# A change to a kernel

A Trainium2 kernel in raw Bass. Each change is traced through the code before it is run; then its result is given, and at the end why.

## The inputs

From the reference program:

~~~python
D_MODEL = 2048
BATCH = 1
SEQ = 256
DEPTH = 1
D_MIX = D_MODEL
D_CONF = D_MIX // 2
D_SC = D_MIX - D_CONF
CONF_KERNEL = 31
SC_KERNEL = 3
D_IN_PROJ = 2 * D_CONF + 3 * D_SC
PEER_HEADS = 8
N_KEYS = 128
N_EXPERTS = N_KEYS * N_KEYS
D_KEY = 256
D_HALF = D_KEY // 2
TOPK_HALF = 16
TOPK = 16
TOKEN_BLOCK = 128
LN_EPS = 1e-5
DEEPNORM_ALPHA = (2.0 * DEPTH) ** 0.25
DEEPNORM_BETA = (8.0 * DEPTH) ** -0.25
kernel_name = 'hybrid_conformer_shortconv_peer_layer'
_drawn_inputs = setup_inputs
def setup_inputs(seed: int = 0) -> dict:
    key = jax.random.key(seed)
    ks = jax.random.split(key, 20)
    f32 = jnp.float32
    L = DEPTH
    def nrm(k, shape, scale):
        return jax.random.normal(k, shape, f32) * scale
    return {
        'x': jax.random.normal(ks[0], (BATCH, SEQ, D_MODEL), f32),
        'w_in': nrm(ks[1], (L, D_MODEL, D_IN_PROJ), D_MODEL ** -0.5),
        'b_in': nrm(ks[2], (L, D_IN_PROJ), 0.02),
        'conf_conv_w': nrm(ks[3], (L, CONF_KERNEL, D_CONF), CONF_KERNEL ** -0.5),
        'conf_conv_b': nrm(ks[4], (L, D_CONF), 0.02),
        'conf_ln_g': 1.0 + nrm(ks[5], (L, D_CONF), 0.02),
        'conf_ln_b': nrm(ks[6], (L, D_CONF), 0.02),
        'sc_conv_w': nrm(ks[7], (L, SC_KERNEL, D_SC), SC_KERNEL ** -0.5),
        'sc_conv_b': nrm(ks[8], (L, D_SC), 0.02),
        'w_out': nrm(ks[9], (L, D_MIX, D_MODEL), D_MIX ** -0.5 * DEEPNORM_BETA),
        'b_out': nrm(ks[10], (L, D_MODEL), 0.02),
        'ln1_g': 1.0 + nrm(ks[11], (L, D_MODEL), 0.02),
        'ln1_b': nrm(ks[12], (L, D_MODEL), 0.02),
        'w_q': nrm(ks[13], (L, D_MODEL, PEER_HEADS * D_KEY), D_MODEL ** -0.5),
        'sub_keys': nrm(ks[14], (L, PEER_HEADS, 2, N_KEYS, D_HALF), D_HALF ** -0.5),
        'peer_u': nrm(ks[15], (L, N_EXPERTS, D_MODEL), D_MODEL ** -0.5),
        'peer_v': nrm(ks[16], (L, N_EXPERTS, D_MODEL), DEEPNORM_BETA),
        'ln2_g': 1.0 + nrm(ks[17], (L, D_MODEL), 0.02),
        'ln2_b': nrm(ks[18], (L, D_MODEL), 0.02),
    }
def setup_inputs(seed=0):
    import zlib
    import numpy as np
    out = dict(_drawn_inputs(seed))
    spreads = {}
    factors = {'conf_ln_g': 2.901, 'conf_ln_b': 3.508, 'sc_conv_b': 2.734, 'ln2_g': 2.826, 'ln2_b': 2.842}
    for name, (base, spread) in spreads.items():
        noise = np.random.default_rng([zlib.crc32(name.encode()), seed]).standard_normal(out[name].shape)
        drawn = base * np.exp(spread * noise) if base else spread * noise
        out[name] = __import__('jax').numpy.asarray(drawn.astype(out[name].dtype))
    for name, factor in factors.items():
        out[name] = (out[name] * factor).astype(out[name].dtype)
    return out
~~~

## The kernel

This version passes the check below. Parts that the changes do not touch are left out, as marked.

~~~python
import concourse.bass as bass
from concourse import mybir
from contextlib import ExitStack
P = 128
T = 256
TB = T // P
D = 2048
KT = D // P
HALF = KT // 2
CONF_TILES = 8
SC_TILES = 8
TAPS = 31
SC_TAPS = 3
HEADS = 8
TOPK = 16
N_KEYS = 128
DCH = 512
NCH = D // DCH
GROUP = 4
GROUPS = N_KEYS // GROUP
# ... lines 21 to 36 stand in the diff
FRACTION = 0x007FFFFF
ONE = 0x3F800000
ALPHA = 2.0 ** 0.25
EPS = 1e-5
RAW = 4
# ... lines 42 to 47 left out
U_Q = U_OUT + NCH * HALF
U_UP = U_Q + 2 * 2 * HEADS
# ... lines 50 to 61 stand in the diff
    return GATE0 + GATE_STEP * m
# ... lines 63 to 73 stand in the diff
LN2_POOL = [(1, 2), (1, 3), (0, 3)]
RAW_LATE = 2
# ... lines 76 to 80 left out
    before = U_DEEP // RAW if raw_slot(u) < RAW else 0
    return before + (u - U_DEEP) // RING + 1
def raw_before(u):
    if u < U_DEEP:
        return u - RAW
# ... lines 86 to 96 stand in the diff
PC_CW = PC_B + 2 * CONF_TILES + 3 * SC_TILES
PC_CB = PC_CW + CONF_TILES * TAPS
# ... lines 99 to 103 left out
def build(nc, x_t, x_nat, w_in, w_out, w_q, u_w, v_w, params, sub_keys, b_out, ln1_g, ln1_b, ln2_g, ln2_b, out):
# ... lines 105 to 108 left out
    u32 = mybir.dt.uint32
    ALU = mybir.AluOpType
    ACT = mybir.ActivationFunctionType
    AX = mybir.AxisListType
    ds = bass.ds
    ctx = ExitStack()
    with ctx:
        def sb(name, shape, dt, where=ctx):
            return where.enter_context(nc.sbuf_tensor(name, shape, dt))
        def sem(name):
            return ctx.enter_context(nc.semaphore(name))
# ... lines 120 to 126 left out
        iota_t = sb("iota_t", [P, N_KEYS, INNER], f16)
        tab1 = sb("tab1", [P, T], f16)
# ... lines 129 to 146 stand in the diff
        early = ExitStack()
        mix_hi = sb("mix_hi", [P, KT, T], f32r, early)
# ... lines 149 to 164 left out
        iota = sb("iota", [P, P], f32, early)
        ident = sb("ident", [P, P], f32, early)
        early.close()
        route = ExitStack()
# ... lines 169 to 180 left out
        sel = sb("sel", [P, 3, TB, HEADS, TOPK], f32, route)
        ssum = sb("ssum", [P, TB, HEADS], f32, route)
        gate = sb("gate", [P, T], f32, route)
# ... lines 184 to 199 stand in the diff
        def raw_of(u):
            slot = raw_slot(u)
            return raw[:, slot, :] if slot < RAW else raw_late[:, slot - RAW, :]
        def parts_of(u):
# ... lines 204 to 232 stand in the diff
            .rearrange("p (t w e) -> p w e t", t=BATCH, w=PARTS, e=N_KEYS)
        eq = [psum[:, 2 + 2 * i:4 + 2 * i, :].rearrange("p k c -> p (k c)")
# ... lines 235 to 240 stand in the diff
            return hid[:, c, :]
        y_banks = [[bank[6], bank[7]], [bank[4], bank[5]], [bank[1], bank[3]], [bank[0], bank[2]]]
# ... lines 243 to 249 stand in the diff
        lo_done = [sem(f"lo_done{i}") for i in range(SPLIT)]
        used = sem("used")
# ... lines 252 to 288 left out
        x1_out = sem("x1_out")
        res_in = sem("res_in")
# ... lines 291 to 294 left out
        rt = sem("rt")
        rt_exp_in = sem("rt_exp_in")
        rt_exp = sem("rt_exp")
        sel_done = sem("sel_done")
        sel_tr = sem("sel_tr")
        tabs_copied = sem("tabs_copied")
        tabs_done = sem("tabs_done")
        gelu_done = sem("gelu_done")
        hid_done = sem("hid_done")
# ... lines 304 to 310 left out
        g_folded = sem("g_folded")
        chi_done = sem("chi_done")
        clo_done = sem("clo_done")
        ln2_in = sem("ln2_in")
# ... lines 315 to 318 left out
        fin = sem("fin")
# ... lines 320 to 347 stand in the diff
            engine.wait_ge(lo_done[slot], u - slot + SPLIT)
# ... lines 349 to 351 left out
        def _(sp):
            def load(u, src):
                if u >= RAW:
                    before = raw_before(u)
                    if before is None:
                        sp.wait_ge(used, USED0 + U_DOWN)
                    else:
                        wait_lo(sp, before, before)
                sp.dma_start(raw_of(u), src).then_inc(raw_in[raw_slot(u)], 16)
# ... lines 361 to 377 left out
            def stream(src, base, first, end):
                for n in range(first, end):
                    u = base + n
                    load(u, src[n])
                    for m in range(copies_by(u), copies_by(u + 1)):
                        copy_unit(m)
# ... lines 384 to 397 left out
            stream(w_q, U_Q, RAW, 2 * RAW)
            sp.wait_ge(x1_done, TB * NCH)
# ... lines 400 to 420 stand in the diff
                             res[:, b, d * DCH:(d + 1) * DCH]).then_inc(out_done, 16)
            sp.wait_ge(out_done, 16 * NCH * TB)
        @block.gpsimd
        def _(pool):
            nc.gpsimd.iota(iota[:, :], [[1, P]], base=0, channel_multiplier=0,
                           allow_small_or_imprecise_dtypes=True).then_inc(iota_done, 1)
# ... lines 427 to 429 left out
            nc.gpsimd.memset(ident[:, :], 0.0).then_inc(pool_done, 1)
# ... lines 431 to 436 stand in the diff
            def stream_rest(first, end):
                assert first % RAW == 0 and end % RAW == 0
                with pool.Fori(first // RAW, end // RAW) as i:
                    for s in range(RAW):
                        if not vector_takes(end - RAW + s):
                            pool.wait_ge(hi_done, RAW * i + s + 1)
# ... lines 443 to 489 stand in the diff
                pool.wait_ge(normed, 2 * n + 2)
                nc.gpsimd.tensor_tensor(res[:, b, sl], res[:, b, sl], ln2g[:, sl], ALU.mult).then_inc(pool_ln, 1)
                pool.wait_ge(pool_ln, n + 1)
                nc.gpsimd.tensor_tensor(res[:, b, sl], res[:, b, sl], ln2b[:, sl], ALU.add).then_inc(fin_pool, 1)
        @block.scalar
        def _(act):
            def hi(u, slot_u):
                if isinstance(u, int) and u >= U_DEEP:
                    act.wait_ge(raw_in[raw_slot(u)], 16 * raw_loads(u))
# ... lines 499 to 505 stand in the diff
            def x_hi(c):
                act.wait_ge(xt_in[c], 16)
                nc.scalar.activation(xt_hi[:, 4 * c:4 * c + 4, :], xt_raw[:, 4 * c:4 * c + 4, :],
                                     ACT.Copy).then_inc(xhi_done, 1)
# ... lines 510 to 582 left out
            for t in range(2 * HEADS):
# ... lines 584 to 590 left out
                nc.scalar.activation(q_t[t % 2][:, :], bank[4 + t % 2][:, 0:T], ACT.Copy).then_inc(qt_done, 1)
                hi(u + HLEAD + 1, u + HLEAD + 1)
            def gelu(c):
                n = gated_tokens(c)
# ... lines 595 to 605 stand in the diff
                    parts.append((bank[6 + c % 2][:, 0:n], 0, n))
# ... lines 607 to 624 stand in the diff
                    act.wait_ge(g_folded, m)
                nc.scalar.activation(gtmp[:, 0:e, :], gate_part(0, 0, e), ACT.Copy).then_inc(g_copied, 1)
            def coef_hi(g):
                act.wait_ge(g_folded, NB)
                if GROUP * (g + 1) > GATE0:
                    act.wait_ge(hid_done, GROUP * (g + 1) - GATE0)
                if g == 1:
                    act.wait_ge(used, USED0 + U_DOWN)
# ... lines 633 to 645 stand in the diff
                if c == 0:
                    scores_out(2 * HEADS - 1)
                if c == EXP_AT:
                    act.wait_ge(rt_exp_in, 1)
                    nc.scalar.activation(sel[:, 2], sel[:, 2], ACT.Exp).then_inc(rt_exp, 1)
                if c == SEL_AT:
# ... lines 652 to 689 stand in the diff
                nc.scalar.activation(rstd[:, b, :], mv[:, b, 1:2], ACT.Sqrt).then_inc(ln_std, 1)
                nc.scalar.activation(neg_mean[:, b, :], mv[:, b, 0:1], ACT.Copy, scale=-1.0).then_inc(neg_done, 1)
# ... lines 692 to 698 stand in the diff
                    act.wait_ge(normed, n_normed)
                    nc.scalar.activation(res[:, b, d * DCH:(d + 1) * DCH], res[:, b, d * DCH:(d + 1) * DCH],
                                         ACT.Copy, scale=rstd[:, b, :]).then_inc(normed, 1)
# ... lines 702 to 707 left out
        def _(dve):
            tt = nc.vector.tensor_tensor
            ts = nc.vector.tensor_scalar
            stt = nc.vector.scalar_tensor_tensor
            def lo(u, slot_u):
# ... lines 713 to 752 left out
                return chain[0]
# ... lines 754 to 760 stand in the diff
                return link(tt(x1_in(b, d), x1_in(b, d), columns(acc, b, d), ALU.add))
            def chunk_stats(b, d, added, x_in):
                dve.wait_ge(ln_chain, added)
                return link(nc.vector.bn_stats(stats[:, b, d, :], x_in(b, d)))
# ... lines 765 to 974 left out
            def matches(n):
                half, b, h = decodes[n]
# ... lines 977 to 979 left out
            for n, (half, b, h) in enumerate(decodes):
                e = eq[n % 2]
                mine = hidx_f[:, b, :, :].rearrange("p (h two) k -> p h two k", two=2)[:, h:h + H4, half, :]
# ... lines 983 to 992 left out
            dve.wait_ge(rt, R[0])
            link_rt(nc.vector.reciprocal(ssum[:, :, :], ssum[:, :, :]))
# ... lines 995 to 1000 stand in the diff
            nc.vector.tensor_single_scalar(gate_e[:, :], gate[:, :].bitcast(u32), EXPONENT,
                                           ALU.bitwise_and).then_inc(tabs_done, 1)
# ... lines 1003 to 1037 left out
            def gates_in(m):
                e = gate_tile(m)
                sl = slice(BATCH * m, BATCH * (m + 1))
# ... lines 1041 to 1043 left out
                stt(gtmp[:, 0:e, :], gate_part(1, 0, e), 1.0 / LOWER, gtmp[:, 0:e, :],
                    ALU.mult, ALU.add).then_inc(g_added, 1)
                dve.wait_ge(g_added, 2 * m + 2)
                dve.wait_ge(gelu_done, PART_OF_TILE * e)
                tt(hid[:, 0:e, sl], hid[:, 0:e, sl], gtmp[:, 0:e, :], ALU.mult).then_inc(g_folded, 1)
            def gate_tile_of(c):
                n = gated_tokens(c)
# ... lines 1051 to 1126 stand in the diff
            for c in range((U_ROUTED - LEAD - U_UP) // 2, N_KEYS):
                u = U_UP + 2 * c + LEAD
# ... lines 1129 to 1138 left out
                if u + 1 >= U_ROUTED:
                    lo(u + 1, u + 1)
                if c > GATE0 and m < NB and at == 2:
# ... lines 1142 to 1157 stand in the diff
                if u == U_DOWN:
                    gate_tile_of(N_KEYS - 1)
                if u in coef_at:
                    coef_lo(coef_at[u])
# ... lines 1162 to 1179 stand in the diff
                scale(b, d, ln2b[:, :], needs, fin, x2_in, res)
            def rstd_out():
# ... lines 1182 to 1190 stand in the diff
            inverse(1, TB + 1)
# ... lines 1192 to 1207 left out
        def _(pe):
            mm = nc.tensor.matmul
            def stationary_unit(u, slot_u, half, dst, x_ready=None):
                wait_lo(pe, u, slot_u)
                hi_w, lo_w = w_hi[slot_u % SPLIT], w_lo[slot_u % SPLIT]
                for k in range(HALF):
# ... lines 1214 to 1216 left out
                    sl = slice(k * P, (k + 1) * P)
# ... lines 1218 to 1317 left out
            pe.wait_ge(qt_done, 2 * HEADS)
            def up(c, c_ring, between=None):
                up_half(c, 0, c_ring)
                if between:
                    between()
# ... lines 1323 to 1328 stand in the diff
                                                sel[:, w, b].rearrange("p h k -> p (h k)"), ident[:, :])
                i.then_inc(sel_tr, 1)
# ... lines 1331 to 1354 left out
                    up(2 * i + r, r)
# ... lines 1356 to 1406 stand in the diff
                        u = down_unit(g, NCH - 1) + h
# ... lines 1408 to 1415 stand in the diff
def kernel(**inputs):
# ... lines 1417 to 1429 left out
    v_w = a["peer_v"][0].reshape(N_KEYS, GROUPS, 2, 2, NCH, DCH).transpose(1, 4, 2, 0, 3, 5)
# ... lines 1431 to 1452 left out
    for name, value in laid.items():
        value = _np.ascontiguousarray(value)
        arrays[f"in_{name}_dram"] = value
        args.append(nc.dram_tensor(f"in_{name}_dram", value.shape, _mybir.dt.from_np(value.dtype),
                                   kind="ExternalInput").ap())
    args.append(nc.dram_tensor("out_dram", _OUT_SHAPE[1:], _mybir.dt.float32, kind="ExternalOutput").ap())
# ... lines 1459 to 1461 left out
~~~

## The check

Each version is built for the chip and then run in the instruction-level simulator with its race detector on. The run must end, and the outputs must be finite and agree with the reference within bounds. A version can fail by a data race, a semaphore race, a deadlock, NaN or inf, wrong values, a read of memory that it has not written, or a refusal by the build. The simulator fills memory that was never written with NaN and refuses most reads of bytes that still belong to an earlier tile.

## Change 1, to the kernel above

~~~diff
--- before.py
+++ after.py
@@ -21,16 +21,15 @@
 BATCH = 8
 INNER = 2
 OUTER = BATCH // INNER
-SPARSE = 64
-TD = T - SPARSE
-NB = TD // BATCH
-HALVES = P // SPARSE
-PICKS = HEADS * TOPK // HALVES
-ROWS = 3
+JOINED = 2
+JCOLS = JOINED * DCH
+NB = T // BATCH
+PICKS = HEADS * TOPK
+ROWS = 4
 PICKS_IN = 16
-PART_OF_TILE = 6
-STAGE = 12
-STORED = 4
+PART_OF_TILE = 2
+DUMP = 16
+DUMPS = N_KEYS // DUMP
 PARTS = 2
 LOWER = 2.0 ** 11
 EXPONENT = 0x7F800000
@@ -50,12 +49,14 @@
 U_DOWN = U_UP + 2 * N_KEYS
 U_END = U_DOWN + 2 * NCH * GROUPS
 EXP_AT = 5
-SEL_AT = 13
-U_ROUTED = U_UP + 32
-GATE0 = 16
+SEL_AT = 14
+U_ROUTED = U_UP + 36
+GATE0 = 18
 GATE_STEP = 3
 COEF0_AT = 122
+DUMP_AT = 115
 LAST = 4
+LAST_ORDER = [0, 2, 1, 3]
 G_LAST = GROUPS - LAST
 U_LAST = U_DOWN + 2 * NCH * G_LAST
 def gate_tile(m):
@@ -63,11 +64,15 @@
 def gated_tokens(c):
     return BATCH * len([m for m in range(NB) if gate_tile(m) <= c])
 def coef_slot(g):
-    return g % 2 if g <= G_LAST else 2 + g - G_LAST - 1
+    return g % 2 if g <= G_LAST else 1 + g - G_LAST
 def down_unit(g, j):
     if g < G_LAST:
         return U_DOWN + 2 * NCH * g + 2 * j
-    return U_LAST + 2 * LAST * j + 2 * (g - G_LAST)
+    return U_LAST + 2 * LAST * LAST_ORDER.index(j) + 2 * (g - G_LAST)
+DOWN_ORDER = [(g, j, h) for g in range(G_LAST) for j in range(NCH) for h in range(2)] + \
+    [(g, j, h) for j in LAST_ORDER for g in range(G_LAST, GROUPS) for h in range(2)]
+def blocks_of(j):
+    return [0] if j < JOINED else [0, 1]
 X1_ORDER = [(0, 0), (0, 1), (0, 2), (1, 0), (1, 1), (0, 3), (1, 2), (1, 3)]
 X1_HALF = 5
 LN2_VECTOR = [(1, 0), (1, 1), (0, 0), (0, 1), (0, 2)]
@@ -86,11 +91,10 @@
     if u - RING >= U_DEEP:
         return u - RING
     return u - RAW if raw_slot(u) < RAW else None
-JOINED = NCH - 1
 V_UNITS = 2 * JOINED * GROUPS
 COPY0, COPY1 = 24, U_DOWN - 8
 def pick_unit(k):
-    return U_DOWN + 20 + (U_LAST - U_DOWN - 18) * k // PICKS
+    return U_DOWN + 34 + (U_LAST - U_DOWN - 22) * k // PICKS
 def acts_issued(k):
     return min(PICKS, PICKS_IN + (4 * max(0, k - ROWS + 1) + 2) // 3)
 PC_B = 0
@@ -129,18 +133,19 @@
         tab2 = sb("tab2", [P, T], f16)
         gate_p = sb("gate_p", [P, T], bf16)
         gate_t = sb("gate_t", [P, PARTS, T], f16)
-        oh1 = sb("oh1", [P, OUTER, N_KEYS, INNER], bf16)
         def coefs(name, where):
-            return [sb(f"{name}_{part}", [P, GROUP, P], f32r, where) for part in ("hi", "lo", "both")]
+            return [sb(f"{name}_{part}", [P, GROUP, T], f32r, where) for part in ("hi", "lo")]
         down0 = ExitStack()
         c_sets = [coefs("c0", down0)]
+        sp_coef = sb("sp_coef", [P, PICKS], f32, down0)
         down0.close()
+        oh1 = sb("oh1", [P, OUTER, N_KEYS, INNER], bf16)
         gtmp = sb("gtmp", [P, N_KEYS, BATCH], f32)
         oh2g = sb("oh2g", [P, OUTER, PARTS, N_KEYS, INNER], f16)
         down1 = ExitStack()
-        c_sets += [coefs(f"c{i}", down1) for i in (1, 2)]
-        rows_late = [sb("rows2", [P, D], f32, down1)]
+        c_sets += [coefs("c1", down1)]
         raw_late = sb("raw_late", [P, RAW_LATE, HALF * P], f32, down1)
+        rows = [sb(f"rows{i}", [P, JCOLS], f32, down1) for i in range(ROWS)]
         down1.close()
         xt_hi = sb("xt_hi", [P, KT, T], f32r)
         xt_lo = sb("xt_lo", [P, KT, T], f32r)
@@ -184,16 +189,18 @@
         gate_e = sb("gate_e", [P, T], u32, route)
         gate_m = sb("gate_m", [P, T], u32, route)
         gate_r = sb("gate_r", [P, T], f32, route)
+        sp_row = sb("sp_row", [P, 2, PICKS], f32, route)
         route.close()
         x1_place = ExitStack()
         sb("x1_pad", [P, 112, T], f32, x1_place)
         acc = sb("acc", [P, TB, D], f32, x1_place)
         x1_place.close()
         down2 = ExitStack()
+        picked = sb("picked", [P, JCOLS], f32, down2)
         res = sb("res", [P, TB, D], f32, down2)
         ln2g = sb("ln2g", [P, D], f32, down2)
         ln2b = sb("ln2b", [P, D], f32, down2)
-        c_sets += [coefs(f"c{i}", down2) for i in (3, 4)]
+        c_sets += [coefs(f"c{i}", down2) for i in (2, 3, 4)]
         tail_hi = [sb(f"tail_hi{i}", [P, HALF * P], f32r, down2) for i in range(SPLIT)]
         tail_lo = [sb(f"tail_lo{i}", [P, HALF * P], f32r, down2) for i in range(SPLIT)]
         down2.close()
@@ -204,29 +211,15 @@
             if isinstance(u, int) and u >= U_END - SPLIT:
                 return tail_hi[u % SPLIT], tail_lo[u % SPLIT]
             return w_hi[u % SPLIT], w_lo[u % SPLIT]
-        hid = sb("hid", [P, N_KEYS, TD], f32)
-        folds = ExitStack()
-        y_part = [[sb(f"y{i}_{part}", [P, DCH], f32r, folds) for part in ("hi", "lo")] for i in range(2)]
-        folds.close()
-        rows = [sb(f"rows{i}", [P, D], f32) for i in range(2)] + rows_late
-        stage = sb("stage", [P, STAGE, SPARSE], f32)
-        picked = sb("picked", [P, D], f32)
-        sp_sel = sb("sp_sel", [P, 3, PICKS], f32)
-        sp_row = sb("sp_row", [P, 3, PICKS], f32)
-        sp_u = sb("sp_u", [P, 3, PICKS], u32)
-        sp_f = sb("sp_f", [P, 3, PICKS], f32)
-        sp_idx = sb("sp_idx", [P, 3, PICKS], u32)
-        sp_act = sb("sp_act", [P, PICKS], f32)
-        sp_coef = sb("sp_coef", [P, PICKS], f32)
-        sp_tok = sb("sp_tok", [P, 2], f32)
-        fold_f = sp_row[:, 0:2, :].rearrange("p a k -> p (a k)")
-        fold = sb("fold", [P, P], f32r)
+        hid = sb("hid", [P, N_KEYS, T], f32)
+        sp_idx = sb("sp_idx", [P, 2, PICKS], u32)
+        sp_once = sb("sp_once", [P, PICKS], bf16)
+        sp_tok = sb("sp_tok", [P, 1], f32)
         x1_dram = nc.dram_tensor("x1_spill", [TB, P, D], f32, kind="Internal").ap()
-        act_dram = nc.dram_tensor("act_spill", [N_KEYS * N_KEYS * SPARSE, 1], f32, kind="Internal").ap()
-        act_tiles = act_dram.rearrange("(c p t) o -> p c (t o)", c=N_KEYS, p=P, t=SPARSE)
+        hid_dram = nc.dram_tensor("hid_spill", [P * N_KEYS * P, 1], f32, kind="Internal").ap()
+        hid_tiles = hid_dram.rearrange("(p c t) o -> p c (t o)", c=N_KEYS, p=P, t=P)
         v_rows = nc.dram_tensor("v_rows", [N_KEYS * N_KEYS, JOINED * DCH], f32, kind="Internal").ap()
         v_rows_of = v_rows.rearrange("(p g e) (j c) -> p g e j c", p=P, e=2, c=DCH)
-        v_ends = v_w.rearrange("u p (e c) -> (u p e) c", c=DCH)
         psum = ctx.enter_context(nc.psum_tensor("psum", [P, 8, DCH], f32))
         bank = [psum[:, i, :] for i in range(8)]
         gate_psum = psum[:, 2:6, :].rearrange("p k c -> p (k c)")\
@@ -235,6 +228,8 @@
               .rearrange("p (h j k) -> p h j k", j=TOPK, k=TOPK) for i in range(2)]
         iota16 = bank[6][:, 0:TOPK * TOPK].rearrange("p (j k) -> p j k", j=TOPK)
         tab_u = bank[7].bitcast(u32).rearrange("p (w b h k) -> p w b h k", w=2, b=TB, h=HEADS)
+        differ = psum[:, 2:6, :].rearrange("p k c -> p (k c)").rearrange("p (a s) -> p a s", a=TOPK)
+        numbers = bank[6][:, TOPK * TOPK:TOPK * TOPK + PICKS]
         def gate_part(w, e0, e1):
             return gate_psum[:, w, e0:e1, :]
         def tile_pair(c):
@@ -243,7 +238,9 @@
         def x1_bank(b, d):
             return y_banks[d][b]
         def v_bank(j, b):
-            return bank[(2 + 2 * j + b) % 8]
+            return bank[2 + j if j < JOINED else 4 + 2 * (j - JOINED) + b]
+        def x2_place(b, d):
+            return picked[:, d * DCH:(d + 1) * DCH] if b and d < JOINED else v_bank(d, b)
         USED0, GLU0, S0, TAPS0 = 1, 2, 2, 1
         raw_in = [sem(f"raw_in{i}") for i in range(RING)]
         hi_done = sem("hi_done")
@@ -320,28 +317,21 @@
         fin_pool = sem("fin_pool")
         y0_done = sem("y0_done")
         v1_done = sem("v1_done")
-        sp_in = sem("sp_in")
         tok_done = sem("tok_done")
         sp_chain = sem("sp_chain")
         idx_done = sem("idx_done")
-        stage_out = sem("stage_out")
+        once_done = sem("once_done")
+        hid_out = sem("hid_out")
         act_in = [sem(f"act_in{i}") for i in range(PICKS // PICKS_IN)]
         coef_done = sem("coef_done")
         v_copied = [sem(f"v_copied{i}") for i in range(2)]
         rows_in = [sem(f"rows_in{i}") for i in range(ROWS)]
         picked_done = sem("picked_done")
-        fold_made = sem("fold_made")
-        split_hi = sem("split_hi")
-        split_lo = sem("split_lo")
-        folded = sem("folded")
-        half_in = sem("half_in")
-        res_added = sem("res_added")
         out_done = sem("out_done")
         block = ctx.enter_context(nc.Block())
         coef_at = {down_unit(g, 0): g + 1 for g in range(G_LAST)}
         for g in range(G_LAST + 1, GROUPS):
             coef_at[down_unit(G_LAST - 1, 0) + 2 * (g - G_LAST)] = g
-        split_at = {U_LAST + 2 * LAST * (j + 1) + (1 if j < NCH - 2 else 5): j for j in range(NCH - 1)}
         PER_HEAD = 2 * 10 + 2 + 10
         def wait_lo(engine, u, slot_u):
             slot = slot_u % SPLIT
@@ -400,21 +390,17 @@
             sp.dma_start(x1_dram.rearrange("b p d -> p b d"), acc[:, :, :]).then_inc(x1_out, 16)
             stream(w_q, U_Q, 2 * RAW, U_UP - U_Q)
             stream(u_w, U_UP, 0, U_DOWN - U_UP)
-            stream(v_w, U_DOWN, 0, 2 * RAW)
-            stream(v_w, U_DOWN, 2 * RAW, 16 * RAW)
-            sp.wait_ge(x1_out, 16)
-            sp.wait_ge(clo_done, 2 * 6)
-            sp.dma_start(res[:, :, :], x1_dram.rearrange("b p d -> p b d")).then_inc(res_in, 16)
-            stream(v_w, U_DOWN, 16 * RAW, 24 * RAW)
-            sp.wait_ge(clo_done, 2 * 11)
-            for dst, src in ((ln2g, ln2_g), (ln2b, ln2_b)):
-                sp.dma_start(dst[:, :], src.to_broadcast([P, D])).then_inc(ln2_in, 16)
-            stream(v_w, U_DOWN, 24 * RAW, U_LAST - U_DOWN)
-            for j in range(NCH):
-                for g in range(G_LAST, GROUPS):
-                    for h in range(2):
-                        u = down_unit(g, j) + h
-                        load(u, v_w[2 * NCH * g + 2 * j + h])
+            for n, (g, j, h) in enumerate(DOWN_ORDER):
+                if n == 16 * RAW:
+                    sp.wait_ge(x1_out, 16)
+                    sp.wait_ge(hid_out, 16 * DUMPS)
+                    sp.wait_ge(clo_done, 5)
+                    sp.dma_start(res[:, :, :], x1_dram.rearrange("b p d -> p b d")).then_inc(res_in, 16)
+                if n == 26 * RAW:
+                    sp.wait_ge(clo_done, 9)
+                    for dst, src in ((ln2g, ln2_g), (ln2b, ln2_b)):
+                        sp.dma_start(dst[:, :], src.to_broadcast([P, D])).then_inc(ln2_in, 16)
+                load(U_DOWN + n, v_w[2 * NCH * g + 2 * j + h])
             for n, (b, d) in enumerate(LN2_VECTOR):
                 sp.wait_ge(fin, n + 1)
                 sp.dma_start(out[b * P:(b + 1) * P, d * DCH:(d + 1) * DCH],
@@ -431,6 +417,8 @@
             nc.gpsimd.memset(ones[:, :], 1.0 / (CONF_TILES * P)).then_inc(pool_done, 1)
             nc.gpsimd.memset(apad[:, :, 0:TAPS - 1], 0.0).then_inc(pool_done, 1)
             nc.gpsimd.memset(scpad[:, 0:SC_TAPS - 1], 0.0).then_inc(pool_done, 1)
+            nc.gpsimd.iota(sp_tok[:, :], [[1, 1]], base=0, channel_multiplier=1,
+                           allow_small_or_imprecise_dtypes=True).then_inc(tok_done, 1)
             pool.wait_ge(pool_done, 4)
             nc.gpsimd.affine_select(out=ident[:, :], in_=ident[:, :], compare_op=ALU.not_equal, fill=1.0,
                                     base=0, pattern=[[-1, P]], channel_multiplier=1).then_inc(pool_done, 1)
@@ -443,47 +431,29 @@
                             nc.gpsimd.tensor_tensor(w_lo[s][:, :], raw[:, s, :], w_hi[s][:, :].bitcast(f32),
                                                     ALU.subtract).then_inc(lo_done[s], SPLIT)
             stream_rest(U_Q, U_UP)
-            pool.wait_ge(x1_out, 16)
-            nc.gpsimd.iota(sp_tok[:, 0:1], [[1, 1]], base=0, channel_multiplier=1,
-                           allow_small_or_imprecise_dtypes=True).then_inc(tok_done, 1)
-            nc.gpsimd.memset(fold_f, 0.0).then_inc(fold_made, 1)
-            pool.wait_ge(fold_made, 1)
-            nc.gpsimd.tensor_tensor(fold_f[:, 0:SPARSE], ident[:, 0:SPARSE], ident[:, SPARSE:P],
-                                    ALU.add).then_inc(fold_made, 1)
-            pool.wait_ge(fold_made, 2)
-            nc.gpsimd.tensor_copy(fold[:, :], fold_f).then_inc(fold_made, 1)
             stream_rest(U_UP, U_ROUTED)
             def gather_rows(k):
                 if k >= ROWS:
                     pool.wait_ge(picked_done, k - ROWS + 1)
-                elif k >= 2:
-                    pool.wait_ge(used, USED0 + U_DOWN)
                 nc.gpsimd.indirect_dma_start(
-                    rows[k % ROWS][:, 0:JOINED * DCH], None, v_rows,
+                    rows[k % ROWS][:, :], None, v_rows,
                     bass.IndirectOffsetOnAxis(sp_idx[:, 1, k:k + 1], 0)).then_inc(rows_in[k % ROWS], 16)
-                nc.gpsimd.indirect_dma_start(
-                    rows[k % ROWS][:, JOINED * DCH:D], None, v_ends,
-                    bass.IndirectOffsetOnAxis(sp_idx[:, 2, k:k + 1], 0)).then_inc(rows_in[k % ROWS], 16)
             def gather_acts(first, end):
                 for k in range(first, end):
                     nc.gpsimd.indirect_dma_start(
-                        sp_act[:, k:k + 1], None, act_dram,
+                        sp_coef[:, k:k + 1], None, hid_dram,
                         bass.IndirectOffsetOnAxis(sp_idx[:, 0, k:k + 1], 0)).then_inc(act_in[k // PICKS_IN], 16)
             pool.wait_ge(idx_done, 1)
-            pool.wait_ge(sel_tr, 1)
             for done in v_copied:
                 pool.wait_ge(done, 16 * V_UNITS // 2)
-            for k in range(2):
+            pool.wait_ge(used, USED0 + U_DOWN)
+            for k in range(ROWS):
                 gather_rows(k)
-            pool.wait_ge(stage_out, 16 * (N_KEYS // STORED))
+            pool.wait_ge(hid_out, 16 * DUMPS)
             gather_acts(0, PICKS_IN)
-            for k in range(2, ROWS):
-                gather_rows(k)
             for k in range(ROWS, PICKS):
                 gather_rows(k)
                 gather_acts(acts_issued(k - 1), acts_issued(k))
-            pool.wait_ge(picked_done, PICKS)
-            nc.gpsimd.dma_start(rows[2][P - SPARSE:P, :], picked[0:SPARSE, :]).then_inc(half_in, 16)
             pool.wait_ge(ln2_in, 32)
             for n, (b, d) in enumerate(LN2_POOL):
                 sl = slice(d * DCH, (d + 1) * DCH)
@@ -499,7 +469,8 @@
                 else:
                     act.wait_ge(raw_in[slot_u % RAW], 16 // RAW * (u - slot_u % RAW) + 16)
                 if isinstance(u, int) and u >= U_END - SPLIT:
-                    act.wait_ge(clo_done, 2 * 26)
+                    act.wait_ge(clo_done, 23)
+                    act.wait_ge(hid_out, 16 * DUMPS)
                 elif not isinstance(u, int) or u >= SPLIT:
                     act.wait_ge(used, USED0 + u - (SPLIT - 1))
                 nc.scalar.activation(parts_of(slot_u)[0][:, :], raw_of(slot_u), ACT.Copy).then_inc(hi_done, 1)
@@ -595,11 +566,9 @@
                 act.wait_ge(used, USED0 + U_UP + 2 * c + 2)
                 if c == 0:
                     act.wait_ge(x1_out, 16)
-                if c >= STAGE and c % STORED == 0:
-                    act.wait_ge(stage_out, 16 * ((c - STAGE) // STORED + 1))
-                parts = [(stage[:, c % STAGE, :], TD, T)]
-                if n < TD:
-                    parts.append((hid[:, c, n:TD], n, TD))
+                parts = []
+                if n < T:
+                    parts.append((hid[:, c, n:T], n, T))
                 if n:
                     if c - 2 >= GATE0:
                         act.wait_ge(hid_done, c - 1 - GATE0)
@@ -607,18 +576,15 @@
                 for dst, t0, t1 in parts:
                     i = nc.scalar.activation(dst, bank[c % 2][:, t0:t1], ACT.Gelu)
                     i.then_inc(gelu_done, PART_OF_TILE // len(parts))
-            def acts_out(c):
-                c0 = c - STORED + 1
-                act.wait_ge(gelu_done, PART_OF_TILE * (c + 1))
-                if c0:
-                    act.wait_ge(stage_out, 16 * (c0 // STORED))
-                act.dma_start(act_tiles[:, c0:c0 + STORED, :], stage[:, c0 % STAGE:c0 % STAGE + STORED, :])\
-                    .then_inc(stage_out, 16)
+            def dump(n):
+                c0, c1 = DUMP * n, DUMP * (n + 1)
+                act.wait_ge(g_folded, NB)
+                if c1 > GATE0:
+                    act.wait_ge(hid_done, c1 - GATE0)
+                act.dma_start(hid_tiles[:, c0:c1, :], hid[:, c0:c1, P:T]).then_inc(hid_out, 16)
             def gates_out(m):
                 e = gate_tile(m)
                 act.wait_ge(g_done, m + 1)
-                if m == 0:
-                    act.wait_ge(sp_in, 32)
                 nc.scalar.activation(hid[:, e:N_KEYS, BATCH * m:BATCH * (m + 1)], gate_part(0, e, N_KEYS), ACT.Copy)\
                     .then_inc(g_copied, 1)
                 if m:
@@ -633,13 +599,13 @@
                 elif 2 <= g <= G_LAST:
                     act.wait_ge(used, USED0 + down_unit(g - 2, NCH - 1) + 2)
                 elif g > G_LAST:
-                    act.wait_ge(clo_done, 2 * 15)
-                hi_c, _, both_c = c_sets[coef_slot(g)]
+                    act.wait_ge(clo_done, 15)
+                    act.wait_ge(hid_out, 16 * DUMPS)
+                hi_c, _ = c_sets[coef_slot(g)]
                 mine = slice(GROUP * g, GROUP * (g + 1))
                 if g == 0:
                     act.wait_ge(g_done, NB)
-                nc.scalar.activation(hi_c[:, :, :], hid[:, mine, 0:P], ACT.Copy).then_inc(chi_done, 1)
-                nc.scalar.activation(both_c[:, :, 0:TD - P], hid[:, mine, P:TD], ACT.Copy).then_inc(chi_done, 1)
+                nc.scalar.activation(hi_c[:, :, :], hid[:, mine, :], ACT.Copy).then_inc(chi_done, 1)
             for c in range(N_KEYS):
                 u = U_UP + 2 * c
                 hi(u + HLEAD, u + HLEAD)
@@ -652,38 +618,22 @@
                     act.wait_ge(sel_tr, 1)
                     nc.scalar.activation(gate[:, :], bank[6][:, 0:T], ACT.Copy).then_inc(tabs_copied, 1)
                     nc.scalar.activation(tab2[:, :], bank[5][:, 0:T], ACT.Copy).then_inc(tabs_copied, 1)
-                    act.wait_ge(sel_done, 1)
-                    for half in range(HALVES):
-                        act.dma_start(sp_sel[half * SPARSE:(half + 1) * SPARSE, :, :],
-                                      sel[P - SPARSE:P, :, TB - 1, half * HEADS // HALVES:(half + 1) * HEADS // HALVES, :]
-                                      .rearrange("p w h k -> p w (h k)")).then_inc(sp_in, 16)
                 for m in range(NB):
                     if gate_tile(m) == c:
                         gates_out(m)
                 hi(u + HLEAD + 1, u + HLEAD + 1)
                 gelu(c)
-                if c % STORED == STORED - 1:
-                    acts_out(c)
+                if DUMP_AT <= c < DUMP_AT + DUMPS - 1:
+                    dump(c - DUMP_AT)
                 if c == COEF0_AT:
                     coef_hi(0)
-            def split_high(j):
-                if j == 0:
-                    act.wait_ge(picked_done, PICKS)
-                if j >= 2:
-                    act.wait_ge(folded, j - 1)
-                if j < NCH - 1:
-                    act.wait_ge(used, USED0 + U_LAST + 2 * LAST * (j + 1))
-                else:
-                    act.wait_ge(v1_done, 1)
-                nc.scalar.activation(y_part[j % 2][0][:, :], v_bank(j, 1), ACT.Copy).then_inc(split_hi, 1)
             for u in range(U_DOWN, U_END):
                 if u + HLEAD < U_END:
                     hi(u + HLEAD, u + HLEAD)
                 if u in coef_at:
                     coef_hi(coef_at[u])
-                if u in split_at:
-                    split_high(split_at[u])
-            split_high(NCH - 1)
+                if u == U_DOWN + 2:
+                    dump(DUMPS - 1)
             n_normed = 0
             for turn, b in enumerate((1, 0)):
                 act.wait_ge(ln_var, TB + turn + 1)
@@ -692,7 +642,7 @@
                 act.wait_ge(neg_done, turn + 1)
                 mine = [d for block, d in LN2_POOL if block == b]
                 for d in mine:
-                    nc.scalar.activation(res[:, b, d * DCH:(d + 1) * DCH], v_bank(d, b),
+                    nc.scalar.activation(res[:, b, d * DCH:(d + 1) * DCH], x2_place(b, d),
                                          ACT.Identity, bias=neg_mean[:, b, :]).then_inc(normed, 1)
                     n_normed += 1
                     act.wait_ge(ln2_rstd, turn + 1)
@@ -754,7 +704,7 @@
             def x1_in(b, d):
                 return y_banks[d][b]
             def x2_in(b, d):
-                return v_bank(d, b)
+                return x2_place(b, d)
             def columns(x, b, d):
                 return x[:, b, d * DCH:(d + 1) * DCH]
             def add_chunk(b, d):
@@ -995,6 +945,36 @@
             dve.wait_ge(rt, R[0])
             tt(sel[:, 2], sel[:, 2], ssum[:, :, :].unsqueeze(3).to_broadcast([P, TB, HEADS, TOPK]),
                ALU.mult).then_inc(sel_done, 1)
+            n_sp = [0]
+            def then(i):
+                n_sp[0] += 1
+                i.then_inc(sp_chain, 1)
+            def after():
+                dve.wait_ge(sp_chain, n_sp[0])
+            first = sel[:, 0, TB - 1].rearrange("p h k -> p (h k)")
+            second = sel[:, 1, TB - 1].rearrange("p h k -> p (h k)")
+            dve.wait_ge(tok_done, 1)
+            dve.wait_ge(rt, R[0])
+            then(ts(sp_row[:, 0], second, float(P), sp_tok[:, 0:1], ALU.mult, ALU.add))
+            then(stt(sp_row[:, 1], first, float(N_KEYS), second, ALU.mult, ALU.add))
+            after()
+            then(stt(sp_row[:, 0], first, float(N_KEYS * P), sp_row[:, 0], ALU.mult, ALU.add))
+            then(nc.vector.tensor_copy(numbers, sp_row[:, 1]))
+            after()
+            nc.vector.tensor_copy(sp_idx[:, :, :], sp_row[:, :, :]).then_inc(idx_done, 1)
+            then(nc.vector.memset(sp_once[:, 0:TOPK], 1.0))
+            for h in range(1, HEADS):
+                n = h * TOPK
+                if h > 1:
+                    after()
+                then(tt(differ[:, :, 0:n], sp_row[:, 1, n:n + TOPK].unsqueeze(2).to_broadcast([P, TOPK, n]),
+                        numbers[:, 0:n].unsqueeze(1).to_broadcast([P, TOPK, n]), ALU.not_equal))
+                after()
+                i = nc.vector.tensor_reduce(sp_once[:, n:n + TOPK], differ[:, :, 0:n], AX.X, ALU.min)
+                if h < HEADS - 1:
+                    then(i)
+                else:
+                    i.then_inc(once_done, 1)
             dve.wait_ge(sel_tr, 1)
             nc.vector.tensor_copy(tab1[:, :], bank[4][:, 0:T]).then_inc(tabs_done, 1)
             dve.wait_ge(tabs_copied, 1)
@@ -1051,76 +1031,25 @@
                 dve.wait_ge(gelu_done, PART_OF_TILE * (c + 1))
                 tt(hid[:, c, 0:n], bank[6 + c % 2][:, 0:n], hid[:, c, 0:n], ALU.mult).then_inc(hid_done, 1)
             def coef_lo(g):
-                hi_c, lo_c, both_c = c_sets[coef_slot(g)]
+                hi_c, lo_c = c_sets[coef_slot(g)]
                 mine = slice(GROUP * g, GROUP * (g + 1))
-                dve.wait_ge(chi_done, 2 * g + 2)
-                tt(lo_c[:, :, :], hid[:, mine, 0:P], hi_c[:, :, :].bitcast(f32), ALU.subtract).then_inc(clo_done, 1)
-                tt(both_c[:, :, TD - P:P], hid[:, mine, P:TD], both_c[:, :, 0:TD - P].bitcast(f32),
-                   ALU.subtract).then_inc(clo_done, 1)
-            def selections():
-                n = [0]
-                def then(i):
-                    n[0] += 1
-                    i.then_inc(sp_chain, 1)
-                dve.wait_ge(sp_in, 32)
-                dve.wait_ge(tok_done, 1)
-                dve.wait_ge(fold_made, 3)
-                then(nc.vector.tensor_copy(sp_u[:, 0, :], sp_sel[:, 1, :]))
-                then(ts(sp_tok[:, 1:2], sp_tok[:, 0:1], float(SPARSE), -float(SPARSE), ALU.is_ge, ALU.mult))
-                then(stt(sp_row[:, 1, :], sp_sel[:, 0, :], float(N_KEYS), sp_sel[:, 1, :], ALU.mult, ALU.add))
-                dve.wait_ge(sp_chain, n[0])
-                then(tt(sp_tok[:, 0:1], sp_tok[:, 0:1], sp_tok[:, 1:2], ALU.add))
-                then(nc.vector.tensor_single_scalar(sp_u[:, 1, :], sp_u[:, 0, :], 1, ALU.bitwise_and))
-                then(nc.vector.tensor_single_scalar(sp_u[:, 2, :], sp_u[:, 0, :], 2, ALU.bitwise_and))
-                dve.wait_ge(sp_chain, n[0])
-                then(nc.vector.tensor_single_scalar(sp_u[:, 0, :], sp_u[:, 0, :], N_KEYS - GROUP, ALU.bitwise_and))
-                dve.wait_ge(sp_chain, n[0])
-                then(nc.vector.tensor_copy(sp_f[:, :, :], sp_u[:, :, :]))
-                dve.wait_ge(sp_chain, n[0])
-                then(stt(sp_row[:, 2, :], sp_f[:, 0, :], float(2 * NCH * 2 * P // GROUP), sp_f[:, 1, :],
-                         ALU.mult, ALU.add))
-                then(stt(sp_row[:, 0, :], sp_sel[:, 1, :], float(P * SPARSE), sp_tok[:, 0:1].to_broadcast([P, PICKS]),
-                         ALU.mult, ALU.add))
-                dve.wait_ge(sp_chain, n[0])
-                then(stt(sp_row[:, 2, :], sp_f[:, 2, :], float(P), sp_row[:, 2, :], ALU.mult, ALU.add))
-                then(stt(sp_row[:, 0, :], sp_sel[:, 0, :], float(SPARSE), sp_row[:, 0, :], ALU.mult, ALU.add))
-                dve.wait_ge(sp_chain, n[0])
-                then(stt(sp_row[:, 2, :], sp_sel[:, 0, :], 2.0, sp_row[:, 2, :], ALU.mult, ALU.add))
-                dve.wait_ge(sp_chain, n[0])
-                then(nc.vector.tensor_scalar_add(sp_row[:, 2, :], sp_row[:, 2, :], float(2 * JOINED * 2 * P)))
-                dve.wait_ge(sp_chain, n[0])
-                nc.vector.tensor_copy(sp_idx[:, :, :], sp_row[:, 0:3, :]).then_inc(idx_done, 1)
+                dve.wait_ge(chi_done, g + 1)
+                tt(lo_c[:, :, :], hid[:, mine, :], hi_c[:, :, :].bitcast(f32), ALU.subtract).then_inc(clo_done, 1)
             def pick_coefs(n):
                 sl = slice(PICKS_IN * n, PICKS_IN * (n + 1))
                 dve.wait_ge(act_in[n], 16 * PICKS_IN)
-                tt(sp_coef[:, sl], sp_act[:, sl], sp_sel[:, 2, sl], ALU.mult).then_inc(coef_done, 1)
+                tt(sp_coef[:, sl], sp_coef[:, sl], sp_once[:, sl], ALU.mult).then_inc(coef_done, 1)
             def pick(k):
                 if k % PICKS_IN == 0:
                     pick_coefs(k // PICKS_IN)
                 dve.wait_ge(coef_done, k // PICKS_IN + 1)
-                dve.wait_ge(rows_in[k % ROWS], 32 * (k // ROWS + 1))
+                dve.wait_ge(rows_in[k % ROWS], 16 * (k // ROWS + 1))
                 if k == 0:
                     i = ts(picked[:, :], rows[0][:, :], sp_coef[:, 0:1], None, ALU.mult)
                 else:
                     dve.wait_ge(picked_done, k)
                     i = stt(picked[:, :], rows[k % ROWS][:, :], sp_coef[:, k:k + 1], picked[:, :], ALU.mult, ALU.add)
                 i.then_inc(picked_done, 1)
-            def split_low(j):
-                dve.wait_ge(split_hi, j + 1)
-                tt(y_part[j % 2][1][:, :], v_bank(j, 1), y_part[j % 2][0][:, :].bitcast(f32),
-                   ALU.subtract).then_inc(split_lo, 1)
-            def add_picked(n):
-                mine = slice(P - SPARSE, P)
-                if n == 0:
-                    dve.wait_ge(picked_done, PICKS)
-                    dve.wait_ge(res_in, 16)
-                    part = picked
-                else:
-                    dve.wait_ge(half_in, 16)
-                    dve.wait_ge(res_added, 1)
-                    part = rows[2]
-                stt(res[mine, TB - 1, :], part[mine, :], 1.0 / ALPHA, res[mine, TB - 1, :],
-                    ALU.mult, ALU.add).then_inc(res_added, 1)
             onehot1(0)
             onehot2(0)
             gated(0)
@@ -1142,16 +1071,10 @@
                     gated(m)
                 if c >= GATE0 and at == 0 and m - 1 < NB:
                     gates_in(m - 1)
-                if c == GATE0 + 4:
-                    selections()
                 if c == COEF0_AT:
                     coef_lo(0)
             def add_down(b, d):
                 return link(stt(x2_in(b, d), columns(res, b, d), ALPHA, x2_in(b, d), ALU.mult, ALU.add))
-            def add_folded(d):
-                dve.wait_ge(folded, d + 1)
-                dve.wait_ge(res_added, 2)
-                chunk_stats(1, d, add_down(1, d), x2_in)
             for u in range(U_DOWN, U_END):
                 if u + LEAD < U_END:
                     lo(u + LEAD, u + LEAD)
@@ -1162,18 +1085,16 @@
                 for k in range(PICKS):
                     if pick_unit(k) == u:
                         pick(k)
-                if u in split_at:
-                    split_low(split_at[u])
-                j, n = (u - U_LAST) // (2 * LAST), (u - U_LAST) % (2 * LAST)
-                if u >= U_LAST:
-                    if j == 0 and n in (5, 7):
-                        add_picked((n - 5) // 2)
-                    if j and n == (2 if j < NCH - 1 else 6):
-                        dve.wait_ge(used, USED0 + U_LAST + 2 * LAST * j)
+                p, n = (u - U_LAST) // (2 * LAST), (u - U_LAST) % (2 * LAST)
+                if u >= U_LAST and p and n in (2, 4):
+                    j, b = LAST_ORDER[p - 1], n // 2 - 1
+                    if b in blocks_of(j):
+                        dve.wait_ge(used, USED0 + U_LAST + 2 * LAST * p)
                         dve.wait_ge(res_in, 16)
-                        chunk_stats(0, j - 1, add_down(0, j - 1), x2_in)
-                    if 0 < j < NCH - 1 and n == 4:
-                        add_folded(j - 1)
+                        chunk_stats(b, j, add_down(b, j), x2_in)
+                if u >= U_LAST and p == NCH - 1 and n in (5, 6):
+                    dve.wait_ge(picked_done, PICKS)
+                    chunk_stats(1, n - 5, add_down(1, n - 5), x2_in)
             def centre2(b, d):
                 return centre(b, d, ln2g[:, :], x2_in)
             def scale2(b, d, needs):
@@ -1182,9 +1103,8 @@
                 dve.wait_ge(ln_chain, chain[0])
                 nc.vector.memset(stats[:, 1, 0, 0:1], 0.0).then_inc(ln2_rstd, 1)
             d = NCH - 1
-            split_low(3)
-            add_folded(2)
-            add_folded(3)
+            dve.wait_ge(v1_done, 1)
+            chunk_stats(1, d, add_down(1, d), x2_in)
             moments(1)
             dve.wait_ge(ln2_in, 32)
             c10 = centre2(1, 0)
@@ -1323,6 +1243,7 @@
                 up_half(c, 1, c_ring)
             def transpose_selections():
                 pe.wait_ge(sel_done, 1)
+                pe.wait_ge(once_done, 1)
                 for w in range(3):
                     for b in range(TB):
                         i = nc.tensor.transpose(bank[4 + w][:, b * P:(b + 1) * P],
@@ -1356,51 +1277,40 @@
             def down(u, ur, j, h, pair, blocks, first=False, last=False):
                 wait_lo(pe, u, ur)
                 hi_w, lo_w = parts_of(ur)
-                hi_c, lo_c, both_c = pair
+                hi_c, lo_c = pair
                 for e in range(2):
                     w1, w2 = hi_w[:, e * DCH:(e + 1) * DCH], lo_w[:, e * DCH:(e + 1) * DCH]
                     st, en = first and h == 0 and e == 0, last and h == 1 and e == 1
                     n = 2 * h + e
-                    if 0 in blocks:
-                        mm(v_bank(j, 0), hi_c[:, n, :], w1, start=st, stop=False)
-                        mm(v_bank(j, 0), hi_c[:, n, :], w2, start=False, stop=False)
-                        i = mm(v_bank(j, 0), lo_c[:, n, :], w1, start=False, stop=en)
-                    if 1 in blocks:
-                        mm(v_bank(j, 1), both_c[:, n, :], w1, start=st, stop=False)
-                        i = mm(v_bank(j, 1), both_c[:, n, :], w2, start=False, stop=en)
+                    for b in blocks:
+                        c1, c2 = hi_c[:, n, b * P:(b + 1) * P], lo_c[:, n, b * P:(b + 1) * P]
+                        mm(v_bank(j, b), c1, w1, start=st, stop=False)
+                        mm(v_bank(j, b), c1, w2, start=False, stop=False)
+                        i = mm(v_bank(j, b), c2, w1, start=False, stop=en)
                 return i
             def group(g, slot, first=False):
-                pe.wait_ge(clo_done, 2 * g + 2)
+                pe.wait_ge(clo_done, g + 1)
                 for j in range(NCH):
                     if first and j == 0:
                         pe.wait_ge(g_added, 2 * NB)
-                    if first and j == 2:
+                    if first and j == 3:
                         pe.wait_ge(hid_done, N_KEYS - GATE0)
-                    if first and j == 3:
-                        pe.wait_ge(gelu_done, PART_OF_TILE * N_KEYS)
                     for h in range(2):
                         n = 2 * j + h
-                        down(U_DOWN + 2 * NCH * g + n, U_DOWN + n, j, h, c_sets[slot], [0, 1], first)\
+                        down(U_DOWN + 2 * NCH * g + n, U_DOWN + n, j, h, c_sets[slot], blocks_of(j), first)\
                             .then_inc(used, 1)
             group(0, 0, True)
             with pe.Fori(0, (G_LAST - 2) // 2) as p:
                 for b in range(2):
                     group(2 * p + 1 + b, 1 - b)
             group(G_LAST - 1, 1)
-            def fold_chunk(j):
-                pe.wait_ge(split_lo, j + 1)
-                mm(v_bank(j, 1), fold[:, :], y_part[j % 2][0][:, :], start=True, stop=False)
-                mm(v_bank(j, 1), fold[:, :], y_part[j % 2][1][:, :], start=False, stop=True).then_inc(folded, 1)
-            pe.wait_ge(fold_made, 3)
-            for j in range(NCH - 1):
+            for j in LAST_ORDER[:-1]:
                 for g in range(G_LAST, GROUPS):
-                    if j == 0:
-                        pe.wait_ge(clo_done, 2 * g + 2)
+                    if j == LAST_ORDER[0]:
+                        pe.wait_ge(clo_done, g + 1)
                     for h in range(2):
                         u = down_unit(g, j) + h
-                        down(u, u, j, h, c_sets[coef_slot(g)], [0, 1], False, g == GROUPS - 1).then_inc(used, 1)
-                        if j and 2 * (g - G_LAST) + h == 2:
-                            fold_chunk(j - 1)
+                        down(u, u, j, h, c_sets[coef_slot(g)], blocks_of(j), False, g == GROUPS - 1).then_inc(used, 1)
             for b in (1, 0):
                 for g in range(G_LAST, GROUPS):
                     for h in range(2):
@@ -1408,8 +1318,6 @@
                         i = down(u, u, NCH - 1, h, c_sets[coef_slot(g)], [b], False, g == GROUPS - 1)
                         if not b:
                             i.then_inc(used, 1)
-                            if (g, h) in ((G_LAST, 0), (G_LAST + 1, 0)):
-                                fold_chunk(2 + g - G_LAST)
                 if b:
                     i.then_inc(v1_done, 1)
 _OUT_SHAPE = (1, T, D)
~~~

### Trace

1. The diff in order:
   - Constants: full-width `NB = 32`, `JOINED = 2`, `PICKS = 128`, `ROWS = 4`; `U_ROUTED`, `GATE0`, `SEL_AT`, `DUMP_AT`.
   - Unit order: `LAST_ORDER`, `DOWN_ORDER`, `blocks_of`, `pick_unit`.
   - SBUF: two-part coefficient sets; `sp_coef`, `rows`, `sp_row`, `picked` moved into overlays; `hid` grows to [P,128,256]; stage and fold buffers go.
   - PSUM: `differ` (banks 2-5), `numbers` (bank 6), new `v_bank`, `x2_place`.
   - Semaphores: `once_done`, `hid_out` in; the fold, split and stage ones out.
   - SP: one down loop with two reload points. Pool: earlier `sp_tok` iota, new gathers. ACT: `dump`, no `split_high`. DVE: duplicate test, new picks and final adds. PE: one block for j 0 and 1.

2. Space. The old tail after the overlays was 96 (hid) + 16 (rows) + 3 (stage) + 8 (picked) + 7.5 (five `sp_` arrays) + 1 + 0.5 KiB and 8 bytes, about 132 KiB. The new one is 128 + 1 + 0.25 KiB and 4 bytes, about 129.25. `oh1` now shares bytes with c0; below xt there are still 2+4+4 = 10 KiB. It shrinks, so no space refusal follows.

3. Overlay on xt (32 KiB): c1 is 8, `raw_late` 8, `rows` 4x4 = 16, exactly 32. Writers: `coef_hi(1)` waits `used, USED0 + U_DOWN`; late raw loads wait the same; Pool has `pool.wait_ge(used, USED0 + U_DOWN)` before the first `gather_rows`. Every up product has read xt by then.

4. Overlay c0 and `sp_coef` on `oh1`/`gtmp`/`oh2g`: c0 is bytes 0-8K, `sp_coef` 8-8.5K, inside `oh2g`. `coef_hi(0)` waits `g_folded, NB` and `g_done, NB`. The gathers into `sp_coef` wait `hid_out` 128, and each dump waits `g_folded, NB`. Closed.

5. Overlay down2 on hid (1 KiB per tile): `picked` is tiles 0-3, `res` 4-19, ln2g 20-27, ln2b 28-35, c2-c4 36-59. The last phase holds eight j=3 units across both passes, implying SPLIT 4, so the tails take 32 KiB, tiles 60-91. Needed groups: `res` 0-4, with `clo_done, 5`; ln2 0-8, with 9; c2-c4 up to 14, with 15; tails up to 22, with 23. The counts are exact. Does the dump still read? SP, `coef_hi` for g > 28 and `hi` for the tails all wait `hid_out, 16 * DUMPS`; `picked` is written after `act_in`, which follows it.

6. Can these waits cycle? The last dump sits on ACT at `u == U_DOWN + 2` and wants `hid_done` 128-18 = 110, whose last increment is DVE's `gate_tile_of(N_KEYS - 1)` at U_DOWN. SP stops at n = 64 wanting clo 5, from `coef_lo(4)` at U_DOWN+24, whose weights are already queued; n = 104 wants clo 9, from U_DOWN+56. No cycle. dump(0) at c = 115 wants `g_folded` 32: `gate_tile(31)` is 111, and `gates_in(31)` runs at c = 111. dump(6) at c = 121 wants `hid_done` 94, tile 111.

7. Dumped data: a tile's tokens 128-255 are final after all folds plus its own `hid_done`. `gelu_done` adds 2 per tile: one part by 2, or two by 1.

8. Indices: `hid_tiles` is (p c t), and `sp_row[:, 0]` is first*16384 + second*128 + token, with token = partition of block 1. Maximum is 2^21 - 1, exact in fp32. `sp_row[:, 1]` is first*128 + second, the v_rows row under `"(p g e) (j c)"`. `copy_unit` is left out; its count is `V_UNITS` = 128, awaited as 1024 on each `v_copied`.

9. Duplicates: hid already sums gates over heads, so an expert picked twice must count once. Head h is compared with `numbers[:, 0:16h]`; min of not_equal gives 0 for a repeat. 16 rows of 128 fill `differ`; n is at most 112. Only one PSUM input is used (`numbers`), and the output is fp32, as the Trainium skill's PSUM page asks. Each compare after h = 1 has `after()`; `numbers` is covered by the `after()` before the `sp_idx` copy. The reduce writes 0 or 1 to bf16 in SBUF, exactly representable; the Trainium skill does not say the builder objects to a min.

10. Does `pick_coefs` read `sp_once` unordered after its last reduce? PE waits `once_done` before the transposes and DVE then waits `sel_tr`, so it is ordered. The same wait keeps transposes off banks 4-6 while `differ` and `numbers` live there.

11. Picks: `pick(0)` waits 16 on rows_in[0]; k = 127 waits 16*32 on slot 3, its 32nd load. Pool reaches k = 16n+3 before `pick(16n)`, with `acts_issued` = 16 + (64n+2)//3, capped at `PICKS`, at least 16n+16. Each `act_in` is waited on at its full 256. The last pick is at U_DOWN + 34 + 202*127//128 = U_DOWN+234, ten units past U_LAST; it is first consumed at U_LAST+29 under `picked_done, PICKS`.

12. Down banks: j 0,1 use 2,3; j 2 uses 4,5; j 3 uses 6,7, each an independent accumulator with start only in group 0. Banks 2-5 are freed by `g_added, 2 * NB`; 6,7 by `hid_done, 110`. Banks 0,1 are no longer outputs, so the dropped `gelu_done` wait protects nothing.

13. Last phase: order 0,2,1,3; units U_LAST + 8*index + 2*(g-28) + h equal the `DOWN_ORDER` index. DVE adds at p = 1 (j 0, block 0), p = 2 (j 2, both), p = 3 (j 1, block 0), then block 1's j 0,1 from `picked`, then (1,3) after `v1_done`. Four block-1 statistics precede `moments(1)`. ACT's Pool chunks are d = 2,3 of block 1 and (0,3), all still PSUM. `coef_slot` yields 0,2,3,4 for groups 28-31.

14. Do wider hid tiles overrun routing data sooner? `gelu(0..13)` writes 14 KiB before the ACT wait on `sel_tr`; the old one wrote 13 tiles of 0.75 KiB. The offsets of route buffers depend on left-out lines 169-180. `x1_pad` of 112 tiles by T matches a 1 KiB tile, and `gates_out(0)` starts at 18 KiB after `g_done`. Not decidable from printed lines. The early `sp_tok` write at 129.25 KiB likewise rests on the unseen extent of `early`.

15. Weighing: no printed line breaks; thresholds 5, 9, 15 and 23 fit the new layout exactly, and the index arithmetic agrees. The riskiest new access is `picked` over hid tiles 0-3, closed by `act_in` behind `hid_out`. What remains is unseen route and early placement, where a race would show. Forecast: it passes.

Verdict before the run: it passes the check (chance of passing: 71 in 100).

### Result

The version passed the check.

## Why change 1 passed

A near version failed with a data race:

~~~text
RaceCondition: Single-core race (core 0)
WRITE(sp_coef) without proper synchronization with prior op READ(c1_hi) which is DVE instruction #1394, but this WRITE is only synchronized with DVE instructions through #1393. The current op is SDMA packets on SWDGE queue 0 (qPoolDynamic) engines 0,1,2,3,4,5,6,7,8,9,10,11,12,13,14,15 (#4 on engine 0).
Prior Instruction I-9760 : DVE TensorTensor wait:S[chi_done]>=2 out=[dt.float32r@c1_lo_set:[[1024, 128], [1, 1024]]] in=[dt.float32@hid_set+1024:[[32768, 128], [1, 1024]], dt.float32@c1_hi_set:[[1024, 128], [1, 1024]]] op=AluOpType.subtract  update:S[clo_done]++1
[cut]
~~~

From that version to this one:

~~~diff
--- before.py
+++ after.py
@@ -134,5 +134,4 @@
         gate_p = sb("gate_p", [P, T], bf16)
         gate_t = sb("gate_t", [P, PARTS, T], f16)
-        oh1 = sb("oh1", [P, OUTER, N_KEYS, INNER], bf16)
         def coefs(name, where):
             return [sb(f"{name}_{part}", [P, GROUP, T], f32r, where) for part in ("hi", "lo")]
@@ -141,4 +140,5 @@
         sp_coef = sb("sp_coef", [P, PICKS], f32, down0)
         down0.close()
+        oh1 = sb("oh1", [P, OUTER, N_KEYS, INNER], bf16)
         gtmp = sb("gtmp", [P, N_KEYS, BATCH], f32)
         oh2g = sb("oh2g", [P, OUTER, PARTS, N_KEYS, INNER], f16)
~~~

The easiest place to break is the memory of `sp_coef`, which this change moves into `down0`. Counted from the start of `c_sets[0]`, that set takes 0-8 KiB and `sp_coef` 8-8.5 KiB. After `down0.close()`, `oh1` reuses 0-2, `gtmp` 2-6 and `oh2g` 6-10 KiB, so `c1_hi` begins at 10 KiB. `sp_coef` overlaps only `oh2g`, whose use ends before the gathers: they wait `hid_out, 16 * DUMPS`, and `dump` first waits `g_folded, NB`.

The line that keeps this right is `oh1 = sb("oh1", ...)` standing after `down0.close()`. In the near version `oh1` came first, outside the overlay. Only `gtmp` and `oh2g`, 8 KiB, then followed `down0`'s start, so `c1_hi` began exactly where `sp_coef` did. The message names that pair: a Pool-queue gather writes `sp_coef`, while DVE's subtract with `chi_done>=2`, which is `coef_lo(1)`, reads `c1_hi`. Nothing in the gather's waits covers that read.

The deciding rule, from the code's overlays and the message, is that two names on the same bytes need an order, here a wait, from the last access of one to the write of the other. In the kernel before the change `sp_coef` had its own allocation after `hid`, outside `down0`.

On a chip. No chip run of this version is shown, and a pass in the simulator leaves that open.

The trace in hindsight. The forecast was right. Step 4 decided it, placing `sp_coef` at 8-8.5 KiB inside `oh2g`; with step 2's 10 KiB this clears c1, though neither step compared it with c1, and step 15 ranked `picked` as riskier.

Step 2 is false: "7.5 (five `sp_` arrays) + 1" should be 3.75 + 0.5 KiB, since the old PICKS was 64; "about 132 KiB" should be about 127.75; "It shrinks" is wrong, as 129.25 is 1.5 KiB more.

Step 14 left the `route` placement open and rests on left-out lines; the pass settles it, and the `early` doubt, for the simulator only. Step 6's trip for `gates_in(31)` and step 8's `copy_unit` also lean on left-out lines.

To carry over. When a buffer moves into an overlay that is closed and reused, add up in bytes what is declared after the close: either the moved buffer ends before the next long-lived region begins, or the accesses of the two must be ordered, as by a wait that covers the last access of whichever is used first.
